# A change to a kernel

A Trainium2 kernel in Tile. Each change is traced through the code before it is run; then its result is given, and at the end why.

## The inputs

From the reference program:

~~~python
D_MODEL = 1024
BATCH = 1
SEQ = 1024
DEPTH = 2
N_A_LAYERS = DEPTH // 2
N_B_LAYERS = DEPTH - N_A_LAYERS
GDN_HEADS = 8
GDN_DK = 128
GDN_DV = 128
GDN_KDIM = GDN_HEADS * GDN_DK
GDN_VDIM = GDN_HEADS * GDN_DV
QKV_DIM = 2 * GDN_KDIM + GDN_VDIM
GDN_PROJ_DIM = QKV_DIM + GDN_VDIM + 2 * GDN_HEADS
CONV_WIDTH = 4
CHUNK = 64
SB_HEADS = 8
SB_DH = D_MODEL // SB_HEADS
SB_DIM = SB_HEADS * SB_DH
Q_BLOCK = 128
D_FF = -(-8 * D_MODEL // (3 * 256)) * 256
EPS = 1e-6
kernel_name = "yoco_gated_deltanet_stick_breaking"
_drawn_inputs = setup_inputs
def setup_inputs(seed: int = 0) -> dict:
    key = jax.random.key(seed)
    ks = jax.random.split(key, 17)
    f32 = jnp.float32
    def dense(k, shape, fan_in, scale=1.0):
        return jax.random.normal(k, shape, f32) * (scale * fan_in ** -0.5)
    def gain(k, shape):
        return 1.0 + 0.02 * jax.random.normal(k, shape, f32)
    out_scale = (2 * DEPTH) ** -0.5
    x = jax.random.normal(ks[0], (BATCH, SEQ, D_MODEL), f32)
    attn_norm = gain(ks[1], (DEPTH, D_MODEL))
    ffn_norm = gain(ks[2], (DEPTH, D_MODEL))
    gdn_w_in = dense(ks[3], (N_A_LAYERS, D_MODEL, GDN_PROJ_DIM), D_MODEL)
    gdn_conv_w = jax.random.normal(ks[4], (N_A_LAYERS, CONV_WIDTH, QKV_DIM), f32) * CONV_WIDTH ** -0.5
    gdn_a_log = jnp.log(jax.random.uniform(ks[5], (N_A_LAYERS, GDN_HEADS), f32, 1.0, 16.0))
    dt = jnp.exp(jax.random.uniform(ks[6], (N_A_LAYERS, GDN_HEADS), f32,
                                    math.log(1e-3), math.log(1e-1)))
    gdn_dt_bias = dt + jnp.log(-jnp.expm1(-dt))
    gdn_o_gain = gain(ks[7], (N_A_LAYERS, GDN_DV))
    gdn_w_out = dense(ks[8], (N_A_LAYERS, GDN_VDIM, D_MODEL), GDN_VDIM, out_scale)
    kv_norm = gain(ks[9], (D_MODEL,))
    w_kv = dense(ks[10], (D_MODEL, 2 * SB_DIM), D_MODEL)
    k_gain = gain(ks[11], (SB_DH,))
    sb_w_q = dense(ks[12], (N_B_LAYERS, D_MODEL, SB_DIM), D_MODEL)
    sb_q_gain = gain(ks[13], (N_B_LAYERS, SB_DH))
    sb_w_out = dense(ks[14], (N_B_LAYERS, SB_DIM, D_MODEL), SB_DIM, out_scale)
    ffn_w_gu = dense(ks[15], (DEPTH, D_MODEL, 2 * D_FF), D_MODEL)
    ffn_w_down = dense(ks[16], (DEPTH, D_FF, D_MODEL), D_FF, out_scale)
    return {"x": x, "attn_norm": attn_norm, "ffn_norm": ffn_norm,
            "gdn_w_in": gdn_w_in, "gdn_conv_w": gdn_conv_w, "gdn_a_log": gdn_a_log,
            "gdn_dt_bias": gdn_dt_bias, "gdn_o_gain": gdn_o_gain, "gdn_w_out": gdn_w_out,
            "kv_norm": kv_norm, "w_kv": w_kv, "k_gain": k_gain,
            "sb_w_q": sb_w_q, "sb_q_gain": sb_q_gain, "sb_w_out": sb_w_out,
            "ffn_w_gu": ffn_w_gu, "ffn_w_down": ffn_w_down}
def setup_inputs(seed=0):
    import zlib
    import numpy as np
    out = dict(_drawn_inputs(seed))
    spreads = {}
    factors = {'attn_norm': 5.203,
     'ffn_norm': 4.965,
     'gdn_o_gain': 8.0,
     'kv_norm': 23.269,
     'k_gain': 22.451,
     'sb_q_gain': 22.782}
    for name, (base, spread) in spreads.items():
        noise = np.random.default_rng([zlib.crc32(name.encode()), seed]).standard_normal(out[name].shape)
        drawn = base * np.exp(spread * noise) if base else spread * noise
        out[name] = __import__('jax').numpy.asarray(drawn.astype(out[name].dtype))
    for name, factor in factors.items():
        out[name] = (out[name] * factor).astype(out[name].dtype)
    return out
~~~

## The kernel

This version passes the check below. Parts that the changes do not touch are left out, as marked.

~~~python
from contextlib import ExitStack
import concourse.bass as bass
import concourse.tile as tile
from concourse import mybir
from concourse.masks import make_identity
from concourse._compat import with_exitstack
F32 = mybir.dt.float32
F32R = mybir.dt.float32r
U8 = mybir.dt.uint8
AF = mybir.ActivationFunctionType
ALU = mybir.AluOpType
AX = mybir.AxisListType
PSUM = bass.MemoryType.PSUM
DRAM = bass.MemoryType.DRAM
P = 128
EPS = 1e-6
# ... lines 17 to 38 left out
):
    nc = tc.nc
    act, dve, pool, pe, sp = nc.scalar, nc.vector, nc.gpsimd, nc.tensor, nc.sync
    x2, out2 = x[0], out[0]
    S, D = x2.shape
    NT = S // P
    KT = D // P
    H = gdn_a_log.shape[1]
    CW = gdn_conv_w.shape[1]
    NU = gdn_conv_w.shape[2] // P
    FF = ffn_w_down.shape[1]
    NF = FF // P
    HB = S // 2
    NTH = NT // 2
    DK = P
    def pool_(name, bufs=1, space=None):
        kw = {} if space is None else {"space": space}
        return ctx.enter_context(tc.tile_pool(name=name, bufs=bufs, **kw))
    cpool = pool_("cpool")
    main = pool_("main")
    pu = pool_("pu", 3, PSUM)
    pi = pool_("pi", 5, PSUM)
    dpool = pool_("dpool", 1, DRAM)
    def u_tile():
        return pu.tile([P, HB], F32, tag="u", name="ups")
    def i_tile(shape=(P, 4, P)):
        return pi.tile(list(shape), F32, tag="i", name="ips")
    def n_tile(shape=(P, S)):
        return main.tile(list(shape), F32, tag="n", name="n", bufs=4)
    def x_tile(dt=F32R):
        return main.tile([P, HB], dt, tag="x", name="x", bufs=4 * KT)
    def bc(ap, n=P):
        return ap.unsqueeze(2).broadcast_to([ap.shape[0], ap.shape[1], n])
    ident = cpool.tile([P, P], F32, name="ident")
    make_identity(nc, ident)
    ones = cpool.tile([P, 1], F32, name="ones")
# ... lines 75 to 80 stand in the diff
        hi = where.tile(shape, F32R, tag=tag, name=tag + "h", bufs=bufs)
        lo = where.tile(shape, F32R, tag=tag, name=tag + "l", bufs=bufs)
        act.copy(hi, raw)
# ... lines 84 to 90 stand in the diff
        return raw
    def col_unit(w2, c0, gain=None):
        raw = col_raw(w2, c0)
        if gain is not None:
            for k in range(0, KT, 2):
# ... lines 96 to 98 left out
    def row_unit(w2, r, tag, bufs, where):
        raw = raw_tile([P, D])
        sp.dma_start(raw, w2[r * P : (r + 1) * P, :])
        return split(raw, tag, bufs, where=where)
    def proj_steps(xT, w, take, m=P):
        for hf in range(2):
            yield from proj_half(xT, w, take, hf, m)
    def proj_half(xT, w, take, hf, m=P):
# ... lines 107 to 117 left out
        for hf in range(2):
# ... lines 119 to 129 left out
        def get(self):
            w = self.ready.pop(0)
            self.fill(1)
            return w
    def run(gen):
        for _ in gen:
            pass
    def proj(*args, **kw):
        run(proj_steps(*args, **kw))
    def merge(*streams):
        streams = [[g, max(total, 1), 0] for g, total in streams]
        while streams:
            st = min(streams, key=lambda v: v[2] / v[1])
            try:
                st[2] += next(st[0])
            except StopIteration:
                streams.remove(st)
    def part(gen, budget):
        while budget > 0:
            cost = next(gen, None)
            if cost is None:
# ... lines 151 to 167 stand in the diff
        def half(self, n=KT):
            if not self.todo:
                self.xT.append([])
                self.todo, self.hn = [(self.hn, kt) for kt in range(KT)], []
            for hn, kt in self.todo[:n]:
# ... lines 173 to 180 left out
                else:
                    g = self.gain[:, kt : kt + 1]
                    act.activation(xh, psf, AF.Copy, scale=g)
                    dve.scalar_tensor_tensor(xl, psf, g, xh, op0=ALU.mult, op1=ALU.subtract)
                self.xT[-1].append((xh, xl))
            self.todo = self.todo[n:]
# ... lines 187 to 194 stand in the diff
            hf, c = divmod(t, NTH)
            sl = slice(c * P, (c + 1) * P)
            for nh in range(2):
                ns = slice(nh * HB, (nh + 1) * HB)
                ps = u_tile()
                for i in range(n):
                    ah, al = hid[i][hf]
# ... lines 202 to 207 left out
    def out_load(oT, hd, n=S):
        raw = raw_tile([P, S])
        sp.dma_start(raw[:, :n], oT[hd][:, :n])
        return raw
    def out_hid(oT, heads, raws=None, last=None):
        hid = [[] for _ in heads]
        if raws is None:
            raws = [out_load(oT, hd, S if last is None or hd != heads[-1] else HB) for hd in heads]
        for hf in range(2):
# ... lines 217 to 225 left out
    def out_rows(w2, heads, hp=None):
        return [row_unit(w2, hd, "w", 4, main) if hp is None else row_unit(w2, hd, "wd", 8, hp) for hd in heads]
    def with_next(steps, fn, *args):
        out = []
        def gen():
            for i, cost in enumerate(steps):
                yield cost
                if i == NT - 1:
                    out.append(fn(*args))
        return out, gen()
    def add_into(acc):
        fresh = not acc
        def put(t, nh, ps):
            if fresh:
                if nh == 0:
                    acc.append([])
                acc[t].append(x_tile(F32))
                act.copy(acc[t][nh], ps)
            else:
                dve.tensor_tensor(acc[t][nh], acc[t][nh], ps, op=ALU.add)
        return put
    def add_rows(acc, src):
        def put(t, nh, ps):
            add(t, nh, ps)
            if nh == 0:
                rows[0] = n_tile()
                sp.dma_start(rows[0][:, :D], src[t * P : (t + 1) * P, :])
            pool.tensor_tensor(acc[t][nh], acc[t][nh], rows[0][:, nh * HB : (nh + 1) * HB], op=ALU.add)
        add, rows = add_into(acc), [None]
        return put
    def final_put(acc, h, done):
        def put(t, nh, ps):
            hs = h[t][:, nh * HB : (nh + 1) * HB]
            dve.tensor_tensor(hs, hs if acc is None else acc[t][nh], ps, op=ALU.add)
            done(t, nh, h[t])
        return put
# ... lines 262 to 268 stand in the diff
                parts = []
                def gate(hf, sl, ps):
                    act.activation(sg[:, sl], ps, AF.Silu)
# ... lines 272 to 279 stand in the diff
                if i == 0:
                    run(proj_two_steps(norm, [(col_unit(w_gu, 0), gate), (col_unit(w_gu, FF), up)]))
                else:
                    proj(norm.xT, col_unit(w_gu, i * P), gate)
                    proj(norm.xT, col_unit(w_gu, FF + i * P), up)
                hid.append(parts)
            ws = [row_unit(w_down, i, "wd", 8, hp) for i in range(f, f + n)]
            f += n
            run(down_steps(hid, ws, final_put(None, h, done if f == NF else lambda t, nh, ht: None)))
# ... lines 289 to 296 stand in the diff
        def load_x(t):
            sp.dma_start(xs[t], x2[t * P : (t + 1) * P, :])
        load_x(0)
        NR1 = CW * NU
# ... lines 301 to 303 left out
        for src in (attn_norm, ffn_norm, kv_norm, gdn_o_gain, k_gain, sb_q_gain):
# ... lines 305 to 307 left out
        for i, ap in enumerate(rows2):
            if i % 2 == 0:
                load_x(1 + i // 2)
            sp.dma_start(vec2[r0 : r0 + ap.shape[0]], ap)
# ... lines 312 to 318 stand in the diff
        for k, c in ((0, 0), (1, 32)):
            sp.dma_start(wab[:, :, c : c + H],
                         wi[:, c_ab + k * H : c_ab + (k + 1) * H].rearrange("(kt p) c -> p kt c", p=P))
        al8 = gp.tile([64, 2], F32, name="al8")
# ... lines 323 to 327 left out
        for t in range(NTH, NT):
            load_x(t)
        vps = i_tile((P, 2, P))
        pe.transpose(vps[:, 0, :NR1], vec1[0:NR1], ident[:NR1, :NR1])
        pe.transpose(vps[:, 1, :NR2], vec2[0:NR2], ident[:NR2, :NR2])
        convc = cpool.tile([P, NR1], F32, name="convc")
        gains = cpool.tile([P, NR2], F32, name="gains")
        dve.tensor_copy(convc, vps[:, 0, :NR1])
        dve.tensor_copy(gains, vps[:, 1, :NR2])
        def gain_cols(i, j, n):
            return gains[:, offs[i] + j * n : offs[i] + (j + 1) * n]
        g_attn = [gain_cols(0, j, KT) for j in range(2)]
        g_ffn = [gain_cols(1, j, KT) for j in range(2)]
        g_kv = gain_cols(2, 0, KT)
        g_k = gain_cols(4, 0, 1)
        og_half = cpool.tile([P, 1], F32, name="og_half")
        dve.tensor_scalar(og_half, gain_cols(3, 0, 1), 0.5, None, op0=ALU.mult)
        g_q = cpool.tile([P, 1], F32, name="g_q")
        dve.tensor_scalar(g_q, gain_cols(5, 0, 1), float(P) ** -0.5, None, op0=ALU.mult)
        norm = Norm(g_attn[0], False)
        xT = norm.xT
        for t in range(NTH):
            norm.tile(xs[t])
        ab_w = split(wab, "w", 4)
        norm.half()
        k0 = split(raw0, "w", 4)
        la = Lookahead(units[1:], lambda u: col_unit(wi, (first[u[1]] + u[0]) * P), 1)
# ... lines 355 to 361 stand in the diff
            pool.memset(v, 1.0)
            pool.affine_select(out=v, in_=v, pattern=[[-2 * b, P // (2 * b)], [0, n]], base=-lo,
                               channel_multiplier=1, compare_op=ALU.is_ge, fill=0.0)
            pool.affine_select(out=v, in_=v, pattern=[[2 * b, P // (2 * b)], [0, n]], base=hi,
                               channel_multiplier=-1, compare_op=ALU.is_ge, fill=0.0)
            return mf
        BB = 16
        NB = P // BB
        mdiag = gp.tile([P, NB, BB], F32, name="mdiag")
        dve.tensor_copy(mdiag.rearrange("p a b -> p (a b)"), block_mask(BB // 2, 0, BB - 1, slice(0, BB)))
        eye = gp.tile([P, BB], F32, name="eye")
        dve.tensor_reduce(eye, ident.rearrange("p (b j) -> p j b", j=BB), axis=AX.X, op=ALU.add)
        mlow16 = gp.tile([P, P], U8, name="mlow16")
        dve.tensor_copy(mlow16, block_mask(16, 16, 31, slice(0, 16)))
        e127 = half("et")[:, 0, :]
        pool.memset(e127, 1.0)
        pool.affine_select(out=e127, in_=e127, pattern=[[0, P]], base=-(P - 1), channel_multiplier=1,
                           compare_op=ALU.is_ge, fill=0.0)
        A8 = slice(32, 32 + H)
        act.activation(al8[A8, 0:1], al8[A8, 0:1], AF.Exp)
        dve.tensor_scalar(al8[A8, 0:1], al8[A8, 0:1], -1.0, None, op0=ALU.mult)
        cmask = y_tile()[:64]
        dve.memset(cmask, 1.0)
        dve.memset(cmask.rearrange("p (c s) -> p c s", s=P)[:, :, 0:1], 0.0)
# ... lines 386 to 391 left out
        def conv_take(u):
# ... lines 393 to 395 left out
            def take(hf, sl, ps):
                if hf == 0:
                    pool.memset(xr[:, 0 : CW - 1], 0.0)
                act.copy(xr[:, CW - 1 + sl.start : CW - 1 + sl.stop], ps)
                ys = y[:, sl]
# ... lines 401 to 412 stand in the diff
            return sz, take
        def small(tag, bufs=4):
            return gp.tile([P, 4], F32, tag=tag, name=tag, bufs=bufs)
        def transpose4(src):
            ps = i_tile()
            for j in range(4):
                pe.transpose(ps[:, j, :], src(j), ident)
            return ps
        def row_squares(out_, ps):
            for j in range(4):
                junk = gp.tile([P, P], F32, tag="junk", name="junk", bufs=2)
                act.activation(junk, ps[:, j, :], AF.Square, accum_out=out_[:, j : j + 1])
        def mm4(lhs, rhs):
            ps = i_tile()
            for j in range(4):
                pe.matmul(ps[:, j, :], lhs[:, j, :], rhs[:, j, :], start=True, stop=True)
            return ps
# ... lines 430 to 490 stand in the diff
            yield 436
# ... lines 492 to 538 stand in the diff
                    pe.matmul(p3[lo, j, hi], p1[hi, j, lo], um[hi, j, hi], start=True, stop=True)
                if hi.stop == 64:
                    for j in range(4):
                        pe.matmul(p3[hi, j, lo], um[hi, j, hi], p1[hi, j, lo], start=True, stop=True)
                    dve.tensor_copy(tm[hi, :, lo], p3[hi, :, lo])
# ... lines 544 to 562 stand in the diff
            for j in range(4):
                c = 4 * hf + j
                if state[0] is None:
                    r = vb[:, j, :]
                else:
# ... lines 568 to 581 stand in the diff
                    ns = gp.tile([P, P], F32, tag="st", name="st", bufs=2)
                    if state[0] is None:
                        dve.tensor_copy(ns, sps)
                    else:
                        dve.scalar_tensor_tensor(ns, state[0], egl[:, c, hd : hd + 1], sps, op0=ALU.mult, op1=ALU.add)
# ... lines 587 to 594 stand in the diff
            dve.scalar_tensor_tensor(ro, ro, 1.0 / P, qe, op0=ALU.mult, op1=ALU.add)
            pool.tensor_tensor(ro, ro, mhalf, op=ALU.pow)
            dve.tensor_tensor(ot, ot, bc(ro), op=ALU.mult)
            pend.append((hd, hf, ot))
            yield 1
        pend, last_og = [], [None]
        def gated_out():
            if not pend:
                return 0
            hd, hf, ot = pend.pop(0)
            otps = transpose4(lambda j: ot[:, j, :])
            og = main.tile([P, 4, P], F32, tag="og", name="og")
            ogf = og.rearrange("p a b -> p (a b)")
            dve.scalar_tensor_tensor(ogf, otps.rearrange("p a b -> p (a b)"), og_half, ys[hd, "z"][hf],
                                     op0=ALU.mult, op1=ALU.mult)
            if (hd, hf) != (H - 1, 1):
                sp.dma_start(oT0[hd, :, hf * HB : (hf + 1) * HB], ogf)
            last_og[0] = ogf
            return 436
        def unit_steps(n):
            for _ in range(n):
                if not units:
                    return
                hd, nm = units[0]
                units.pop(0)
                w = la.get()
                ys[hd, nm], take = z_take() if nm == "z" else conv_take(first[nm] + hd)
                yield from proj_steps(xT, w, take)
        ys[units.pop(0)], take0 = conv_take(first["k"])
# ... lines 624 to 627 left out
        act.activation(sp2, sp2, AF.Exp, scale=-1.0)
# ... lines 629 to 634 left out
        for c in range(NT):
            pe.transpose(cps[:, c, :], rows[:, c * P : (c + 1) * P], ident[:64, :64])
        cols = half("kd").rearrange("p a (b c) -> p (a b) c", c=64)
        act.copy(cols, cps)
# ... lines 639 to 645 stand in the diff
        act.activation(egl, glps, AF.Exp)
# ... lines 647 to 659 stand in the diff
            yield from unit_steps(len(units) - 1)
            w2 = gdn_w_out[0]
            ws = out_rows(w2, groups[0][:1])
            raws = [out_load(oT0, hd) for hd in groups[0]]
            yield from unit_steps(1)
            hid = out_hid(oT0, groups[0], raws)
            ws += out_rows(w2, groups[0][1:])
            for i in range(3):
# ... lines 668 to 671 left out
                if i < 2:
                    hid, ws = out[0], out_rows(w2, groups[i + 1])
        fill = filler()
        def late():
            yield 2000
            yield gated_out()
# ... lines 678 to 684 stand in the diff
        run(part(fill, 4500))
        gated_out()
    def mixer_tail(groups, oT, w2, acc, hp, done, before=(), last=None):
        h = [hp.tile([P, D], F32, tag="h", name="h", bufs=NT) for _ in range(NT)]
        for g in groups:
            final = g is groups[-1]
            hid, ws = out_hid(oT, g, None, last if final else None), out_rows(w2, g, hp)
# ... lines 692 to 695 left out
    hsp = dpool.tile([S, D], F32, name="hsp")
    with tc.tile_pool(name="ffn0", bufs=1) as hp:
        norm = Norm(g_ffn[0])
# ... lines 699 to 705 left out
        xT = norm1.xT
    oT1 = dpool.tile([H, P, S], F32, name="oT1")
    with tc.tile_pool(name="sba", bufs=1) as ap_:
        tc.keep_in_program_order(act.preload_act_table_set("natural_log_exp_and_others"))
# ... lines 710 to 716 stand in the diff
        def with_posts(gen):
            for cost in gen:
                clock[0] += cost
                yield cost
                while posts and posts[0][0] <= clock[0]:
                    _, fn, args = posts.pop(0)
                    yield fn(*args)
        def flush():
            while posts:
                _, fn, args = posts.pop(0)
                fn(*args)
        def transpose_half(f, hf):
            tps = i_tile()
            for j in range(4):
# ... lines 731 to 741 stand in the diff
            return z_tile("z") if hd == 0 else n_tile()
        def q_take(hd):
            hi, lo = sb_tile("q", "qh"), sb_tile("q", "ql")
            ss = ap_.tile([P, NT], F32, tag="ssq", name="ssq", bufs=2)
            f = f_tile(hd)
            def norm(hf):
                row_norm(ss[:, 4 * hf : 4 * hf + 4], transpose_half(f, hf))
                return 436
            def take(hf, sl, ps):
                act.copy(f[:, sl], ps)
                act.activation(hi[:, sl], ps, AF.Copy, scale=g_q)
                dve.scalar_tensor_tensor(lo[:, sl], ps, g_q, hi[:, sl], op0=ALU.mult, op1=ALU.subtract)
                post(POST, norm, hf)
# ... lines 755 to 762 left out
                ss = ap_.tile([P, 4], F32, tag="ss", name="ss", bufs=4)
# ... lines 764 to 777 left out
            def take(hf, sl, ps):
                act.copy(f[:, sl], ps)
                post(POST, norm, hf)
            return take
        def v_take(hd):
# ... lines 783 to 791 left out
            def take(hf, sl, ps):
                act.copy(f[:, sl], ps)
# ... lines 794 to 805 stand in the diff
                zps = i_tile((P, 512))
                pe.matmul(zps[:, :n], qh[:, ts_], kh[:, ss_], start=True, stop=False)
                pe.matmul(zps[:, :n], qh[:, ts_], kl[:, ss_], start=False, stop=False)
                pe.matmul(zps[:, :n], ql[:, ts_], kh[:, ss_], start=False, stop=True)
# ... lines 810 to 824 stand in the diff
            pr, b = divmod(tb, 2)
            if b == 0:
                ats[hd, pr] = [ap_.tile([P, NT, 2 * P], F32R, tag="att", name="att" + n, bufs=4) for n in "hl"]
            ath, atl = ats[hd, pr]
# ... lines 829 to 838 left out
        def sb_values(hd, pr):
# ... lines 840 to 854 left out
            if pr == NT // 2 - 1:
                sp.dma_start(oT1[hd], of)
        def sb_order():
            blocks = [(hd, tb) for hd in range(H) for tb in range(NT)]
# ... lines 859 to 866 stand in the diff
                    hd, tb = blocks[k - 3]
                    yield at_, sb_values(hd, tb // 2)
# ... lines 869 to 872 left out
        src = {"q": (sb_w_q[0], 0, g_attn[1]), "k": (w_kv, 0, g_kv), "v": (w_kv, H, g_kv)}
        units = [(hd, n) for hd in range(H) for n in "kqv"]
        la1 = Lookahead(units, lambda u: col_unit(src[u[1]][0], (src[u[1]][1] + u[0]) * P, src[u[1]][2]))
        def qkv_steps(hd):
            yield from with_posts(head_all(hd))
        def head_all(hd):
            takes = [k_take, q_take, v_take]
            if hd == 0:
# ... lines 881 to 903 stand in the diff
        h = mixer_tail(groups[2:], oT1, sb_w_out[0], acc, hp, norm.row, fill)
        ffn(h, norm, ffn_w_gu[1], ffn_w_down[1], hp,
            lambda t, nh, ht: sp.dma_start(out2[t * P : (t + 1) * P, nh * HB : (nh + 1) * HB],
                                           ht[:, nh * HB : (nh + 1) * HB]))
# ... lines 908 to 910 left out
def kernel(**inputs):
# ... lines 912 to 918 left out
    for name in _INS:
        a = _np.ascontiguousarray(inputs[name])
        arrays[f"in_{name}_dram"] = a
        args.append(nc.dram_tensor(f"in_{name}_dram", a.shape, _mybir.dt.from_np(a.dtype), kind="ExternalInput").ap())
    for i, (shape, dtype) in enumerate(_OUTS):
        dt = _mybir.dt.from_np(_np.dtype(dtype))
        args.append(nc.dram_tensor(f"out_{i}_dram", shape, dt, kind="ExternalOutput").ap())
# ... lines 926 to 930 left out
~~~

## The check

Each version is built for the chip and then run in the instruction-level simulator with its race detector on. The run must end, and the outputs must be finite and agree with the reference within bounds. A version can fail by a data race, a semaphore race, a deadlock, NaN or inf, wrong values, a read of memory that it has not written, or a refusal by the build. The simulator fills memory that was never written with NaN and refuses most reads of bytes that still belong to an earlier tile. Tile gives a tile its slot at its first write; tiles of one tag take their slots in the order in which the code first writes them, while other ready work may be reordered; a deadlock over slots is found when the kernel is built.

## Change 1, to the kernel above

~~~diff
--- before.py
+++ after.py
@@ -75,6 +75,8 @@
     pool.memset(ones, 1.0)
     mhalf = cpool.tile([P, 4], F32, name="mhalf")
     pool.memset(mhalf, -0.5)
+    phalf = cpool.tile([P, 4], F32, name="phalf")
+    pool.memset(phalf, 0.5)
     def split(raw, tag, bufs, shape=None, where=None):
         shape = list(raw.shape) if shape is None else shape
         where = main if where is None else where
@@ -84,7 +86,7 @@
         dve.tensor_tensor(lo, raw, hi, op=ALU.subtract)
         return hi, lo
     def raw_tile(shape):
-        return main.tile(shape, F32, tag="raw", name="raw", bufs=2)
+        return main.tile(shape, F32, tag="raw", name="raw", bufs=3)
     def col_raw(w2, c0):
         raw = raw_tile([P, KT, P])
         sp.dma_start(raw, w2[:, c0 : c0 + P].rearrange("(kt p) c -> p kt c", p=P))
@@ -151,17 +153,22 @@
                 return
             budget -= cost
             yield cost
+    SCL = 'dada'
+    ROW1 = eval('{7:2,8:1,9:1,10:1,11:1,12:1,13:1}')
+    ROW = eval('{8:2,9:1,10:1,11:1,12:1,13:1,14:1}')
     class Norm:
         def __init__(self, gain, odd_act=True):
             self.gain, self.odd_act, self.xT, self.hn, self.todo = gain, odd_act, [], [], []
         def tile(self, ht):
             n = n_tile()
             ss = main.tile([P, 1], F32, tag="nss", name="nss", bufs=4)
-            act.activation(n, ht, AF.Square, accum_out=ss)
-            pool.tensor_scalar(ss, ss, 1.0 / D, EPS, op0=ALU.mult, op1=ALU.add)
-            pool.tensor_tensor(ss, ss, mhalf[:, 0:1], op=ALU.pow)
-            if self.odd_act and len(self.hn) % 2:
+            act.activation(n, ht, AF.Square, scale=float(D) ** -0.5, accum_out=ss)
+            pool.scalar_tensor_tensor(ss, ss, EPS, mhalf[:, 0:1], op0=ALU.add, op1=ALU.pow)
+            e = SCL[len(self.hn) % 4] if self.odd_act else "d"
+            if e == "a":
                 act.activation(n, ht, AF.Copy, scale=ss)
+            elif e == "p":
+                pool.tensor_scalar(n, ht, ss, None, op0=ALU.mult)
             else:
                 dve.tensor_scalar(n, ht, ss, None, op0=ALU.mult)
             self.hn.append(n)
@@ -187,8 +194,9 @@
         def row(self, t, nh, ht):
             if nh == 1:
                 self.tile(ht)
-            if (t, nh) in ((NTH - 1, 1), (NTH, 0)):
-                self.half(KT // 2)
+            k = (ROW if self.gain is not None else ROW1).get(2 * t + nh, 0)
+            if k:
+                self.half(k)
     def down_steps(hid, w, put):
         n = len(hid)
         for t in range(NT):
@@ -262,7 +270,7 @@
     def ffn(h, norm, w_gu, w_down, hp, done):
         f = 0
         while f < NF:
-            n = 3 if (NF - f) % 3 == 0 or NF - f > 4 else 2
+            n = 2 if (NF - f) % 3 else 3
             hid = []
             for i in range(f, f + n):
                 sg = n_tile()
@@ -272,8 +280,8 @@
                 def up(hf, sl, ps):
                     s = sg[:, sl]
                     dve.tensor_tensor(s, s, ps, op=ALU.mult)
-                    ah = hp.tile([P, HB], F32R, tag="hid", name="hidh", bufs=18)
-                    al = hp.tile([P, HB], F32R, tag="hid", name="hidl", bufs=18)
+                    ah = hp.tile([P, HB], F32R, tag="hid", name="hidh", bufs=16)
+                    al = hp.tile([P, HB], F32R, tag="hid", name="hidl", bufs=16)
                     act.copy(ah, s)
                     dve.tensor_tensor(al, s, ah, op=ALU.subtract)
                     parts.append((ah, al))
@@ -289,8 +297,9 @@
     oT0 = dpool.tile([H, P, S], F32, name="oT0")
     gcd = dpool.tile([H, S], F32, name="gcd")
     with tc.tile_pool(name="gdn", bufs=1) as gp:
-        def half(tag, bufs=2):
-            return gp.tile([P, 4, P], F32, tag=tag, name=tag, bufs=bufs)
+        HALVES = {"et": 3, "kd": 3, "tmp": 3, "sz": 3, "tm": 1, "ot": 1}
+        def half(tag):
+            return gp.tile([P, 4, P], F32, tag=tag, name=tag, bufs=HALVES.get(tag, 2))
         def y_tile():
             return gp.tile([P, S], F32, tag="y", name="y", bufs=7)
         xs = [y_tile() for _ in range(NT)]
@@ -312,7 +321,7 @@
             offs.append(r0)
             r0 += ap.shape[0]
         NR2 = r0
-        wab = half("sz", 3).rearrange("p a (b c) -> p (a b) c", c=64)
+        wab = half("sz").rearrange("p a (b c) -> p (a b) c", c=64)
         dve.memset(wab, 0.0)
         wi = gdn_w_in[0]
         c_ab = 4 * H * P
@@ -355,7 +364,7 @@
         for t in range(NTH, NT):
             norm.tile(xs[t])
         def block_mask(b, lo, hi, cols):
-            mf = half("a")[:, 0, :]
+            mf = half("p1")[:, 0, :]
             pool.memset(mf, 0.0)
             v = mf.rearrange("p (j r) -> p j r", r=2 * b)[:, :, cols]
             n = v.shape[2]
@@ -401,12 +410,12 @@
                 dve.tensor_scalar(ys, xr[:, sl], w[0], None, op0=ALU.mult)
                 for j in range(1, CW):
                     dve.scalar_tensor_tensor(ys, xr[:, j + sl.start : j + sl.stop], w[j], ys, op0=ALU.mult, op1=ALU.add)
-                th = half("tmp", 3).rearrange("p a b -> p (a b)")
+                th = half("tmp").rearrange("p a b -> p (a b)")
                 act.activation(th, ys, AF.Tanh, scale=0.5)
                 dve.scalar_tensor_tensor(ys, th, 1.0, ys, op0=ALU.add, op1=ALU.mult)
             return y, take
         def z_take():
-            sz = [half("sz", 3).rearrange("p a b -> p (a b)") for _ in range(2)]
+            sz = [half("sz").rearrange("p a b -> p (a b)") for _ in range(2)]
             def take(hf, sl, ps):
                 act.activation(sz[hf], ps, AF.Tanh, scale=0.5)
                 dve.scalar_tensor_tensor(sz[hf], sz[hf], 1.0, ps, op0=ALU.add, op1=ALU.mult)
@@ -430,61 +439,71 @@
         def mbc(m):
             return m.unsqueeze(1).broadcast_to([P, 4, P])
         ys, st = {}, {}
-        def prep_steps(hd, hf):
-            yk, yv, yq = (ys[hd, n] for n in "kvq")
+        LV, CH, VN = [float(v) for v in '700,360,360'.split(',')]; GAP, D1 = [float(v) for v in '300,200'.split(',')]
+        def of_half(hf, t):
+            return t[:, hf * HB : (hf + 1) * HB].rearrange("p (a b) -> p a b", b=P)
+        def prep_k_steps(hd, hf):
             cs = slice(4 * hf, 4 * hf + 4)
-            fs = slice(hf * HB, (hf + 1) * HB)
-            def hv(t):
-                return t[:, fs].rearrange("p (a b) -> p a b", b=P)
-            k4, v4, q4 = hv(yk), hv(yv), hv(yq)
-            gb = half("gb", 2)
-            sp.dma_start(gb.rearrange("p a b -> p (a b)"), gcd[hd, fs].partition_broadcast(P))
-            df = half("tmp", 3)
+            k4 = of_half(hf, ys[hd, "k"])
+            gb = half("gb")
+            sp.dma_start(gb.rearrange("p a b -> p (a b)"), gcd[hd, hf * HB : (hf + 1) * HB].partition_broadcast(P))
+            df = half("tmp")
             dve.tensor_tensor(df, gb, bc(gcc[:, cs, hd]), op=ALU.subtract)
-            a = half("a")
-            pool.affine_select(out=a, in_=df, pattern=[[0, 4], [-1, P]], base=-1, channel_multiplier=1,
-                               compare_op=ALU.is_ge, fill=30000.0)
-            act.activation(a, a, AF.Exp, scale=-1.0)
-            yield 1
-            kps = transpose4(lambda j: k4[:, j, :])
-            rk, r2, bp, bg = small("rk"), small("r2"), small("bp"), small("bg")
-            row_squares(rk, kps)
-            dve.tensor_scalar(rk, rk, 4.0 * EPS, None, op0=ALU.add)
-            dve.reciprocal(r2, rk)
-            dve.tensor_tensor(bp, r2, nb[:, cs, hd], op=ALU.mult)
-            yield 436
-            gps = mm4(k4, k4)
-            for j in range(4):
-                dve.scalar_tensor_tensor(a[:, j, :], gps[:, j, :], bp[:, j : j + 1], a[:, j, :],
-                                         op0=ALU.mult, op1=ALU.mult)
-            kd = half("kd")
-            dve.tensor_tensor(kd, kps, bc(ekd[:, cs, hd]), op=ALU.mult)
-            yield 872
-            am = half("tmp", 3)
-            pool.tensor_tensor(am.rearrange("p a (b j) -> p a b j", j=BB), a.rearrange("p a (b j) -> p a b j", j=BB),
-                               mdiag.unsqueeze(1).broadcast_to([P, 4, NB, BB]), op=ALU.mult)
-            ad = gp.tile([P, 4, BB], F32, tag="ad", name="ad", bufs=2)
-            dve.tensor_reduce(ad, am.rearrange("p a (b j) -> p a j b", j=BB), axis=AX.X, op=ALU.add)
-            adv = dpool.tile([P, 4 * BB], F32, tag="adr", name="adr", bufs=2)
-            sp.dma_start(adv, ad.rearrange("p a b -> p (a b)"))
-            ab = gp.tile([P, BB, 4, BB], F32, tag="ab", name="ab", bufs=2)
-            abf = ab.rearrange("p s c j -> p (s c j)")
-            for b in range(NB):
-                src = adv[b * BB : (b + 1) * BB, :].rearrange("s x -> (s x)")
-                sp.dma_start(abf[b * BB : (b + 1) * BB, :], src.partition_broadcast(BB))
-            yield gated_out()
             et = half("et")
             pool.affine_select(out=et, in_=df, pattern=[[0, 4], [1, P]], base=0, channel_multiplier=-1,
                                compare_op=ALU.is_ge, fill=-30000.0)
             act.activation(et, et, AF.Exp)
             act.activation(gb, gb, AF.Exp)
-            dve.tensor_tensor(bg, r2, nbeg[:, cs, hd], op=ALU.mult)
-            pool.tensor_tensor(rk, rk, mhalf, op=ALU.pow)
-            pool.tensor_tensor(rk, rk, hb[:, cs, hd], op=ALU.mult)
-            aps = transpose4(lambda j: a[:, j, :])
+            yield 1
+            kps = transpose4(lambda j: k4[:, j, :])
+            rk, bp, bn = small("rk"), small("bp"), small("bn")
+            row_squares(rk, kps)
+            dve.tensor_scalar(rk, rk, 4.0 * EPS, None, op0=ALU.add)
+            dve.reciprocal(bp, rk)
+            dve.tensor_tensor(bn, bp, nb[:, cs, hd], op=ALU.mult)
+            pool.tensor_tensor(rk, rk, phalf, op=ALU.pow)
+            pool.tensor_scalar(rk, rk, -0.5, None, op0=ALU.mult)
+            yield 436
+            gps = mm4(k4, k4)
             at = half("at")
-            act.copy(at, aps)
-            yield 436
+            for j in range(4):
+                dve.scalar_tensor_tensor(at[:, j, :], gps[:, j, :], bn[:, j : j + 1], et[:, j, :],
+                                         op0=ALU.mult, op1=ALU.mult)
+            kd = half("kd")
+            dve.tensor_tensor(kd, kps, bc(ekd[:, cs, hd]), op=ALU.mult)
+            yield 872
+            am = half("tmp")
+            pool.tensor_tensor(am.rearrange("p a (b j) -> p a b j", j=BB), at.rearrange("p a (b j) -> p a b j", j=BB),
+                               mdiag.unsqueeze(1).broadcast_to([P, 4, NB, BB]), op=ALU.mult)
+            yield D1
+            ad = gp.tile([P, 4, BB], F32, tag="ad", name="ad", bufs=2)
+            dve.tensor_reduce(ad, am.rearrange("p a (b j) -> p a j b", j=BB), axis=AX.X, op=ALU.add)
+            adv = dpool.tile([P, 4 * BB], F32, tag="adr", name="adr", bufs=2)
+            sp.dma_start(adv, ad.rearrange("p a b -> p (a b)"))
+            ab = gp.tile([P, BB, 4, BB], F32, tag="ab", name="ab", bufs=1)
+            abf = ab.rearrange("p s c j -> p (s c j)")
+            for b in range(NB):
+                src = adv[b * BB : (b + 1) * BB, :].rearrange("s x -> (s x)")
+                sp.dma_start(abf[b * BB : (b + 1) * BB, :], src.partition_broadcast(BB))
+            st[hd, hf] = (k4, gb, et, rk, bn, at, kd, ab)
+            yield 1
+        def prep_steps(hd, hf):
+            k4, gb, et, rk, bn, at, kd, ab = st[hd, hf]
+            v4, q4 = of_half(hf, ys[hd, "v"]), of_half(hf, ys[hd, "q"])
+            t16 = gp.tile([P, 4, BB], F32, tag="tc", name="tc", bufs=2)
+            pool.tensor_copy(t16, eye.unsqueeze(1).broadcast_to([P, 4, BB]))
+            pr = gp.tile([P, 4, BB], F32, tag="pr", name="pr", bufs=2)
+            for s_ in range(BB - 1):
+                r_ = slice(s_ + 1, BB)
+                pool.tensor_tensor(pr[:, :, r_], ab[:, s_, :, r_],
+                                   t16[:, :, s_ : s_ + 1].broadcast_to([P, 4, BB - 1 - s_]), op=ALU.mult)
+                pool.tensor_tensor(t16[:, :, r_], t16[:, :, r_], pr[:, :, r_], op=ALU.add)
+            um = half("um")
+            pool.tensor_tensor(um.rearrange("p a (b j) -> p a b j", j=BB), t16.unsqueeze(2).broadcast_to([P, 4, NB, BB]),
+                               mdiag.unsqueeze(1).broadcast_to([P, 4, NB, BB]), op=ALU.mult)
+            qd = half("qd")
+            pool.tensor_tensor(qd, q4, gb, op=ALU.mult)
+            yield 1
             vps_ = transpose4(lambda j: v4[:, j, :])
             vb = half("vb")
             dve.tensor_tensor(vb, vps_, bc(rk), op=ALU.mult)
@@ -492,47 +511,35 @@
             kqps = mm4(k4, q4)
             dve.tensor_tensor(et, kqps, et, op=ALU.mult)
             yield 872
+            yield gated_out()
             qps = transpose4(lambda j: q4[:, j, :])
             qe = small("qe")
             row_squares(qe, qps)
             dve.tensor_scalar(qe, qe, EPS * DK, 4.0 * EPS * EPS * DK, op0=ALU.mult, op1=ALU.add)
+            st[hd, hf] = (k4, at, kd, vb, qd, et, bn, qe, um)
             yield 436
-            t16 = gp.tile([P, 4, BB], F32, tag="tc", name="tc", bufs=2)
-            pool.tensor_copy(t16, eye.unsqueeze(1).broadcast_to([P, 4, BB]))
-            pr = gp.tile([P, 4, BB], F32, tag="pr", name="pr", bufs=2)
-            for s_ in range(BB - 1, 0, -1):
-                pool.tensor_tensor(pr[:, :, :s_], ab[:, s_, :, :s_], t16[:, :, s_ : s_ + 1].broadcast_to([P, 4, s_]),
-                                   op=ALU.mult)
-                pool.tensor_tensor(t16[:, :, :s_], t16[:, :, :s_], pr[:, :, :s_], op=ALU.add)
-            tm = half("tm", 1)
-            pool.tensor_tensor(tm.rearrange("p a (b j) -> p a b j", j=BB), t16.unsqueeze(2).broadcast_to([P, 4, NB, BB]),
-                               mdiag.unsqueeze(1).broadcast_to([P, 4, NB, BB]), op=ALU.mult)
-            qd = half("qd")
-            pool.tensor_tensor(qd, q4, gb, op=ALU.mult)
-            st[hd, hf] = (k4, at, kd, vb, qd, et, bg, qe, tm)
-            yield 1
         state = [None]
         def scan_steps(hd, hf):
-            k4, at, kd, vb, qd, et, bg, qe, tm = st.pop((hd, hf))
-            um = half("um")
+            k4, at, kd, vb, qd, et, bn, qe, um = st.pop((hd, hf))
+            tm = half("tm")
             umf, tmf = um.rearrange("p a b -> p (a b)"), tm.rearrange("p a b -> p (a b)")
-            dve.transpose(umf, tmf)
+            dve.transpose(tmf, umf)
             yield 1
             p1ps = mm4(at, tm)
             p1 = half("p1")
             act.copy(p1, p1ps)
-            yield 872
+            yield LV
             p2 = mm4(um, p1)
             dve.copy_predicated(tm, mbc(mlow16), p2)
             dve.transpose(umf, tmf)
-            yield 872
+            yield LV
             pairs = [(slice(b, b + 32), slice(b + 32, b + 64)) for b in (0, 64)]
             p1ps, p1 = i_tile(), half("p1")
             for lo, hi in pairs:
                 for j in range(4):
                     pe.matmul(p1ps[hi, j, lo], at[lo, j, hi], tm[lo, j, lo], start=True, stop=True)
                 act.copy(p1[hi, :, lo], p1ps[hi, :, lo])
-            yield 640
+            yield LV
             p3 = i_tile()
             for lo, hi in pairs:
                 for j in range(4):
@@ -544,19 +551,19 @@
                     act.copy(um[lo, :, hi], p3[lo, :, hi])
                 else:
                     dve.tensor_copy(um[lo, :, hi], p3[lo, :, hi])
-            yield 850
+            yield LV
             lo, hi = slice(0, 64), slice(64, P)
             p1ps = i_tile()
             for j in range(4):
                 pe.matmul(p1ps[hi, j, lo], at[lo, j, hi], tm[lo, j, lo], start=True, stop=True)
             p1 = half("p1")
             act.copy(p1[hi, :, lo], p1ps[hi, :, lo])
-            yield 472
+            yield LV
             p3 = i_tile()
             for j in range(4):
                 pe.matmul(p3[lo, j, lo], p1[hi, j, lo], um[hi, j, hi], start=True, stop=True)
             act.copy(um[lo, :, hi], p3[lo, :, lo])
-            yield 472
+            yield LV
             if hf == 0:
                 state[0] = None
             ops = i_tile()
@@ -568,14 +575,14 @@
                     rps = i_tile((P, P))
                     pe.matmul(rps, k4[:, j, :], state[0], start=True, stop=True)
                     r = gp.tile([P, P], F32, tag="r", name="r", bufs=2)
-                    dve.scalar_tensor_tensor(r, rps, bg[:, j : j + 1], vb[:, j, :], op0=ALU.mult, op1=ALU.add)
+                    dve.scalar_tensor_tensor(r, rps, eg[:, c, hd : hd + 1], vb[:, j, :], op0=ALU.mult, op1=ALU.add)
                     pe.matmul(ops[:, j, :], qd[:, j, :], state[0], start=True, stop=False)
-                    yield 436
+                    yield CH
                 vnps = i_tile((P, P))
                 pe.matmul(vnps, um[:, j, :], r, start=True, stop=True)
                 vn = gp.tile([P, P], F32, tag="vn", name="vn", bufs=2)
-                dve.tensor_copy(vn, vnps)
-                yield 218
+                dve.tensor_scalar(vn, vnps, bn[:, j : j + 1], None, op0=ALU.mult)
+                yield VN
                 if c < NT - 1:
                     sps = i_tile((P, P))
                     pe.matmul(sps, kd[:, j, :], vn, start=True, stop=True)
@@ -587,8 +594,8 @@
                 pe.matmul(ops[:, j, :], et[:, j, :], vn, start=state[0] is None, stop=True)
                 if c < NT - 1:
                     state[0] = ns
-                yield 436
-            ot = half("ot", 1)
+                yield CH
+            ot = half("ot")
             act.copy(ot, ops)
             ro = small("ro")
             row_squares(ro, ops)
@@ -639,7 +646,7 @@
         beta, gc = cols[:, :, 0:H], cols[:, :, 32 : 32 + H]
         def col_tile(nm):
             return gp.tile([P, NT, H], F32, name=nm)
-        gcc, nb, hb, nbeg, ekd, egl = (col_tile(n) for n in ("gcc", "nb", "hb", "nbeg", "ekd", "egl"))
+        gcc, nb, eg, ekd, egl = (col_tile(n) for n in ("gcc", "nb", "eg", "ekd", "egl"))
         dve.tensor_copy(gcc, gc)
         glps = i_tile((P, NT, H))
         pe.matmul(glps.rearrange("p a b -> p (a b)"), e127, gcc.rearrange("p a b -> p (a b)"), start=True, stop=True)
@@ -647,13 +654,17 @@
         dve.tensor_tensor(ekd, glps, gcc, op=ALU.subtract)
         act.activation(ekd, ekd, AF.Exp)
         dve.tensor_scalar(nb, beta, -1.0, None, op0=ALU.mult)
-        dve.tensor_scalar(hb, beta, 0.5, None, op0=ALU.mult)
-        act.activation(nbeg, gcc, AF.Exp)
-        dve.tensor_tensor(nbeg, nbeg, nb, op=ALU.mult)
-        PREP, SCAN, UNIT = 3600, 7500, 10272
-        run(unit_steps(2))
-        merge((prep_steps(0, 0), PREP), (unit_steps(2), 2 * UNIT))
+        act.activation(eg, gcc, AF.Exp)
+        FRONT = float('1'); PREP, SCAN = [int(v) for v in '4200,8000'.split(',')]; UNIT=10272
+        merge((prep_k_steps(0, 0), 3000), (unit_steps(2), 2 * UNIT))
         items = [(hd, hf) for hd in range(H) for hf in range(2)]
+        def next_steps(k):
+            if k < len(items):
+                yield from prep_steps(*items[k])
+            yield GAP
+            if k + 1 < len(items):
+                yield from prep_k_steps(*items[k + 1])
+        merge((next_steps(0), PREP), (unit_steps(2), 2 * UNIT))
         groups = [(0, 1), (2, 3), (4, 5), (6, 7)]
         acc = []
         def filler():
@@ -678,7 +689,7 @@
         for k, it in enumerate(items):
             streams = [(scan_steps(*it), SCAN), (part(fill, 2 * UNIT), 2 * UNIT)]
             if k + 1 < len(items):
-                streams.append((prep_steps(*items[k + 1]), PREP))
+                streams.append((next_steps(k + 1), PREP))
             else:
                 streams.append((late(), 4 * UNIT))
             merge(*streams)
@@ -710,7 +721,7 @@
         def sb_tile(tag, nm):
             return ap_.tile([P, S], F32R, tag=tag, name=nm, bufs=4 if tag != "v" else 3)
         posts, clock = [], [0]
-        POST, SCALE, BACK = 3000, 1500, 2000
+        POST, SCALE, BACK = [int(v) for v in '3000,2000,3000'.split(',')]
         def post(delay, fn, *args):
             posts.append((clock[0] + delay, fn, args))
             posts.sort(key=lambda p: p[0])
@@ -731,11 +742,10 @@
                 pe.transpose(tps[:, j, :], f[:, hf * HB + j * P : hf * HB + (j + 1) * P], ident)
             return tps
         def row_norm(s_, tps):
-            sq = ap_.tile([P, 4, P], F32, tag="sq", name="sq", bufs=2)
-            act.activation(sq, tps, AF.Square)
+            sq = main.tile([P, 4, P], F32, tag="og", name="sq")
+            act.activation(sq, tps, AF.Square, scale=float(P) ** -0.5)
             dve.tensor_reduce(s_, sq, axis=AX.X, op=ALU.add)
-            pool.tensor_scalar(s_, s_, 1.0 / P, EPS, op0=ALU.mult, op1=ALU.add)
-            pool.tensor_tensor(s_, s_, mhalf, op=ALU.pow)
+            pool.scalar_tensor_tensor(s_, s_, EPS, mhalf, op0=ALU.add, op1=ALU.pow)
         def z_tile(tag):
             return ap_.tile([P, S], F32, tag=tag, name=tag, bufs=3 if tag == "z" else 2)
         def f_tile(hd):
@@ -794,12 +804,15 @@
                 post(POST, rows, hf)
             return take
         qkv, zs, ats, ofs = {}, {}, {}, {}
-        def sb_weights(hd, tb):
+        WR, *PRE = [int(v) for v in '4,1,9'.split(',')]
+        chains = {}
+        def sb_logs(hd, tb, later):
             (qh, ql, qs), (kh, kl) = qkv[hd, "q"], qkv[hd, "k"]
             w = (tb + 1) * P
             ts_ = slice(tb * P, (tb + 1) * P)
             z, l = z_tile("z"), z_tile("l")
             sc = qs[:, tb : tb + 1]
+            next(later, None)
             for s0 in range(0, w, 512):
                 n = min(512, w - s0)
                 ss_ = slice(s0, s0 + n)
@@ -810,15 +823,24 @@
                 act.activation(l[:, ss_], zps[:, :n], AF.Abs, scale=sc)
                 dve.tensor_scalar(z[:, ss_], zps[:, :n], sc, None, op0=ALU.mult)
                 yield 3 * max(107, n * 0.417)
+                next(later, None)
+            run(later)
             act.activation(l[:, :w], l[:, :w], AF.Exp, scale=-1.0)
             act.activation(l[:, :w], l[:, :w], AF.Ln, bias=1.0)
+            chains[hd, tb] = (z, l)
+        def sb_weights(hd, tb):
+            z, l = chains.pop((hd, tb))
+            w = (tb + 1) * P
+            ts_ = slice(tb * P, (tb + 1) * P)
             dve.scalar_tensor_tensor(l[:, :w], z[:, :w], 0.0, l[:, :w], op0=ALU.max, op1=ALU.add)
             for v, fill in ((l[:, ts_], 0.0), (z[:, ts_], -1e30)):
                 pool.affine_select(out=v, in_=v, pattern=[[-1, P]], base=-1, channel_multiplier=1,
                                    compare_op=ALU.is_ge, fill=fill)
+            yield 1
             rv = l[:, :w][:, ::-1]
             dve.tensor_tensor_scan(rv, rv, rv, 0.0, op0=ALU.add, op1=ALU.bypass)
             dve.tensor_tensor(z[:, :w], z[:, :w], l[:, :w], op=ALU.subtract)
+            yield 1
             act.activation(z[:, :w], z[:, :w], AF.Exp)
             zs[hd, tb] = z
         def sb_transpose(hd, tb):
@@ -859,8 +881,8 @@
             n = len(blocks)
             for k in range(n + 3):
                 at_ = blocks[min(k, n - 1)][0]
-                if k < n:
-                    yield at_, sb_weights(*blocks[k])
+                later = sb_weights(*blocks[k - 1]) if 1 <= k < n + 1 else iter(())
+                yield at_, sb_logs(*blocks[k], later) if k < n else later
                 if 2 <= k < n + 2:
                     yield at_, sb_transpose(*blocks[k - 2])
                 if k >= 3 and blocks[k - 3][1] % 2:
@@ -881,23 +903,40 @@
                 yield from proj_two_steps(norm1, [(la1.ready.pop(0), takes.pop(0)(hd)) for _ in range(2)])
                 la1.fill(2)
             for take in takes:
-                yield from proj_steps(xT, la1.get(), take(hd))
-        ATT, QKV = 22000, 35000
+                last = hd == H - 1 and take is takes[-1]
+                for i, cost in enumerate(proj_steps(xT, la1.get(), take(hd))):
+                    yield cost
+                    if last and i in PRE:
+                        next(fill)
+        ATT, QKV = [int(v) for v in '24000,35000'.split(',')]
+        groups = [(0, 1), (2, 3), (4, 5), (6, 7)]
+        acc = []
+        def tail():
+            g0, g1 = groups[:2]
+            w2 = sb_w_out[0]
+            raws = [out_load(oT1, hd) for hd in g0]
+            ws = out_rows(w2, g0[:1])
+            yield 0
+            hid = out_hid(oT1, g0, raws)
+            ws += out_rows(w2, g0[1:])
+            yield 0
+            ws1 = []
+            def with_rows(steps):
+                for i, cost in enumerate(steps):
+                    yield cost
+                    if i == WR:
+                        ws1.extend(row_unit(w2, hd, tag, 4, ap_) for hd, tag in zip(g1, "kq"))
+            out, steps = with_next(down_steps(hid, ws, add_into(acc)), out_hid, oT1, g1)
+            yield from with_rows(steps)
+            yield from down_steps(out[0], ws1, add_rows(acc, hsp))
+        fill = tail()
         run(qkv_steps(0))
         flush()
-        groups = [(0, 1), (2, 3), (4, 5), (6, 7)]
         for hd in range(H):
             if hd + 1 < H:
                 merge((sb_steps(hd), ATT), (qkv_steps(hd + 1), QKV))
             else:
                 flush()
-                acc = []
-                def tail():
-                    hid, ws = out_hid(oT1, groups[0]), out_rows(sb_w_out[0], groups[0])
-                    out, steps = with_next(down_steps(hid, ws, add_into(acc)), out_hid, oT1, groups[1])
-                    yield from steps
-                    yield from down_steps(out[0], out_rows(sb_w_out[0], groups[1]), add_rows(acc, hsp))
-                fill = tail()
                 merge((sb_steps(hd), ATT), (part(fill, 3 * UNIT), 3 * UNIT))
     with tc.tile_pool(name="ffn1", bufs=1) as hp:
         norm = Norm(g_ffn[1])
~~~

### Trace

1. The hunks in order.
 - `phalf` [P,4] added in `cpool`; tag "raw" 2 to 3 slots.
 - `Norm.tile`: scale moved into Square, pool `scalar_tensor_tensor` for add and pow; `SCL`. `Norm.row`: `half` spread by `ROW`/`ROW1`.
 - `ffn`: group sizes; tag "hid" 18 to 16.
 - gdn: `half` takes slots from `HALVES`; masks move from "a" to "p1".
 - `prep_steps` split into `prep_k_steps` and `prep_steps`; tags "et", "kd" 3, "ab" 1, "a" gone; `um` in prep, `tm` in scan.
 - scan: `eg` replaces `bg`, `vn` scaled by `bn`; column tiles `hb`, `nbeg` go.
 - Item loop: `next_steps` prepares k two items ahead.
 - `row_norm`: `sq` in main's tag "og".
 - `sb_weights` split into `sb_logs` and `sb_weights`.
 - `tail` starts earlier and puts rows in `ap_` tags "k" and "q".

2. Norm arithmetic. Square with scale D**-0.5 accumulates sum(x²)/D; then `(ss + EPS) pow -0.5` is the old value. `mhalf[:, 0:1]` matches [P,1], and in `row_norm` `mhalf` matches [P,4]. All operands are SBUF, so the Trainium skill's ban on GpSimd in PSUM is kept, and the pool already ran `pow`. "dada" indexed by `len(self.hn) % 4` gives ACT at 1 and 3, as before; no "p" occurs.

3. Does `row` consume each `todo` fully? `ROW` sums 2+6=8 over keys 8..14, `ROW1` 2+6=8 over keys 7..13. At key 7 tile 3 is appended before `half(2)`, so four tiles are captured. At key 9 `self.tile` appends to the fresh `self.hn`, while `todo` keeps the old list. Both finish before key 15.

4. Slots of "n" (4) there: n(4)'s first write stands at key 9, the last reads of n(0..3) at key 14 (13 for `ROW1`). Is that a cycle? The remaining transposes need n(0..3), PSUM and "x" slots, and `put` needs u tiles and h. None needs n(4). The blocked Square waits while other ready work goes on; then n(4..7) take the slots. It costs time only.

5. FFN: D_FF=2816, NF=22. NF-f runs 22 (2), 20 (2), 18, 15, ..., 3 (3 each), summing to 22. A group of 3 holds 3·2·2=12 hid tiles, below 16. The next group's writes stand after the `down_steps` that free them.

6. Space in the FFN phase, bytes per partition. main: raw 12288, n 16512, x 65536, w 16384, og 2048, nss 128. hp: h 32768, wd 32768, hid 32768. cpool: ident 512, ones 32, mhalf 32, phalf 32, convc 384, gains 192, og_half 32, g_q 32. The sum is 212448 against about 212,800. Raw's +4096 is paid by hid's -4096, so only `phalf` is new, against some 400 spare. gdn: +4096 raw, +2048 et, +2048 kd, -4096 a, -4096 ab, less a column tile: not larger. sba: +4096 raw, -4096 from the two `sq` slots, plus `phalf`.

7. GDN algebra. `et[s,t]` = exp(gc_t-gc_s) for t>=s, else 0. `at[s,t]` = (k_s·k_t)·bn_s·et, bn=-beta/rk. Before, beta/rk sat on the row t; now it sits on column s. With u=(beta/rk)·w the system is w_t + sum_s k_t·k_s·e·(beta_s/rk_s)·w_s = sqrt(rk)·v/2 - e^g·kS. `rk` becomes -0.5·sqrt(rk), so `vb` is the negated v term; `r` adds `eg`·kS; `vn` = bn·(T r) restores the sign. It agrees with the old u' in magnitude and sign.

8. `at` now carries a diagonal; can it leak? In the 16-block solve, `r_ = slice(s_ + 1, BB)` uses only j>s; widths 15 at s_=0, 8 at s_=7, 1 at s_=14 match `BB - 1 - s_`. A row x with x=e+x·at gives (I-at)^-1, which is `um`. `dve.transpose(tmf, umf)` gives `tm` since the 16-blocks lie inside 32-blocks. In `p2` only rows 16..31, columns 0..15 of each 32 are taken, T11·A10·T00 with no diagonal block. The 32 and 64 levels read `at[lo, j, hi]`. No leak.

9. Operands: `gps` is the one PSUM input of the `at` instruction, `rps` of `r`, `vnps` of `vn`; `eg[:, c, hd : hd + 1]` and `bn[:, j : j + 1]` are [P,1] fp32. `et` feeds `at` before `prep_steps` overwrites it. `ab` is read in full only where the partition broadcasts wrote it; its layout [s,c,j] is unchanged.

10. Slots with preparation two ahead. During scan k, `prep_k(k+2)` runs: et and kd hold k, k+1, k+2 in 3; `bn` three of 4; gb(k+1) is last used for `qd` before gb(k+2); ab(k+1) is read before ab(k+2) in the same generator. "at" has 2: at(k+2) needs at(k) free. Its last read follows about 2801 of SCAN 8000 (35%); at(k+2) stands beyond 2500 of PREP 4200 (about 60%). Even reversed, at(k)'s matmuls need nothing from at(k+2). um has two (k, k+1), tm one per scan.

11. Are the inputs ready? The old code read k, v, q after two units, so those are v0 and q0. `prep_k(0,0)` needs only k0, set by `take0` (its run is left out). The second merge makes z0 and k1; item 0's look-ahead (1,0) reads k1, item 1's prep reads v1, q1 made in item 0, item 2's look-ahead reads k2 made in item 1. The k, v and q tiles in y peak at 3+3=6, within its 7 slots. `gated_out` stands around 31% of the stream, before the second new sz half at about 50%. Last item: `k + 1 < len(items)` stops the look-ahead.

12. Attention chain. At k, `later` is `sb_weights(blocks[k-1])`, whose `chains` entry was stored by the finished `sb_logs`. `run(later)` completes it, so `zs[k-2]` exists when `sb_transpose(k-2)` runs. z: k, k-1, k-2 in 3; l: k, k-1 in 2. At k=64 `later` is yielded alone; at k=0 it is empty. `sq` is [P,4,P] in og's single slot: Square, then reduce, then free.

13. `tail`. raws take 2 and one row load 1, of 3 raw slots; oT1 heads 0 and 1 were stored long before. w slots free as the q and then v projections end, neither needing `tail`. ws1 takes 2 of 4 slots in "k" and 2 in "q"; head 6's q/k are finished at that merge and head 7 holds two of each.

14. Is ws1 read after `ap_` closes? Two down passes of two heads cost about 2·2·UNIT, if the omitted yield counts its 96 matmuls at 214. The budget is 3·UNIT, and `fill` is handed on to `mixer_tail` inside "ffn1". So about one UNIT of matmuls probably reads "k"/"q" tiles after the `with`. Releases depend on all accessors of a tile, recorded over the whole trace, so hp's reuse of those bytes would wait; ws1's readers need only "x", "n" and u tiles, which gives no cycle. Whether the builder objects to a tile named after its pool's exit is not shown; the cost and mixer lines are left out.

15. Weighing: arithmetic, slot counts, space and operands close. The riskiest new access is ws1 in `ap_`, closed only by the release depending on every accessor; next is n(4) before n(0..3) are drained, closed by `self.todo` holding the old list with no need of n(4). No certain fault stands, and the forecast is that the version passes, with the pool lifetime as the reservation.

Verdict before the run: it passes the check (chance of passing: 75 in 100).

### Result

The version was refused by the build.

~~~text
ValueError: I-133: Engine Pool is invalid for TensorScalarPtr instruction. Must be DVE. A scalar_tensor_tensor runs only on the Vector engine (DVE), and the compiler refuses the program. Use nc.vector.scalar_tensor_tensor
  line 966, in kernel: yoco_kernel(tc, *args)
  line 359, in yoco_kernel: norm.tile(xs[t])
  line 166, in tile: pool.scalar_tensor_tensor(ss, ss, EPS, mhalf[:, 0:1], op0=ALU.add, op1=ALU.pow)
~~~

## Trying a fix

The message refuses the instruction built by `pool.scalar_tensor_tensor` at line 166, in `Norm.tile`: a `scalar_tensor_tensor` becomes a TensorScalarPtr instruction, which this build admits only on the Vector engine. Lines 359 and 966 are its callers, and the first `norm.tile(xs[t])` already reaches it. The change set it off by fusing the add of `EPS` and the power into one Pool instruction. Step 2 checked memory spaces and shapes, but took earlier use of `pow` on Pool as cover for a different instruction. `row_norm` has the same slip and would be refused next. A repair has to supply (ss + EPS) to the power -0.5 with accepted forms. The passing kernel ran an immediate `tensor_scalar` and then `tensor_tensor` with `mhalf` on Pool; moving the fused call to Vector would rest on an untried `pow` there.

~~~diff
--- before.py
+++ after.py
@@ -164,5 +164,6 @@
             ss = main.tile([P, 1], F32, tag="nss", name="nss", bufs=4)
             act.activation(n, ht, AF.Square, scale=float(D) ** -0.5, accum_out=ss)
-            pool.scalar_tensor_tensor(ss, ss, EPS, mhalf[:, 0:1], op0=ALU.add, op1=ALU.pow)
+            pool.tensor_scalar(ss, ss, EPS, None, op0=ALU.add)
+            pool.tensor_tensor(ss, ss, mhalf[:, 0:1], op=ALU.pow)
             e = SCL[len(self.hn) % 4] if self.odd_act else "d"
             if e == "a":
@@ -746,5 +747,6 @@
             act.activation(sq, tps, AF.Square, scale=float(P) ** -0.5)
             dve.tensor_reduce(s_, sq, axis=AX.X, op=ALU.add)
-            pool.scalar_tensor_tensor(s_, s_, EPS, mhalf, op0=ALU.add, op1=ALU.pow)
+            pool.tensor_scalar(s_, s_, EPS, None, op0=ALU.add)
+            pool.tensor_tensor(s_, s_, mhalf, op=ALU.pow)
         def z_tile(tag):
             return ap_.tile([P, S], F32, tag=tag, name=tag, bufs=3 if tag == "z" else 2)
~~~

Both printed Pool uses of the refused form go, and the two instructions in their place have forms that the passing kernel or the change already uses on Pool. The mean is still formed by the scale inside Square, so the values stay as traced. No tile, slot or byte is added. The build stopped early, so a later fault may still show, above all the `ws1` tiles of `ap_` read after that pool closes. That reservation lowers the chance. Chance of passing: 75 in 100.

The patched version passed the check.

The patched version passed the check, so the build accepts the split form in both `Norm.tile` and `row_norm`, and the version is correct in the simulator; it was not run on a chip. The patch cures the fault. It gives up only the fusion of the add and the power into one Pool instruction; the scale stays inside Square. The message shows that the call in `Norm.tile` had to go. The refused build never reached the one in `row_norm`, but that was the same Pool method and falls under the same rule.

## Why change 1 failed

The rule that decides comes from the message: `scalar_tensor_tensor` runs only on the Vector engine, and the compiler refuses the program otherwise. Before the change the add went through an immediate `pool.tensor_scalar` and the power through `pool.tensor_tensor`, two forms that the build accepts on Pool, and the printed `scalar_tensor_tensor` calls were all on `dve`.

On a chip. The build refuses this version, so no program exists and nothing reaches a chip.

The trace in hindsight. Step 2 visited the exact line and passed it. It tested shape, memory and the PSUM ban, then added that the pool already ran `pow`. Step 9 went through operands again, on Vector instructions, and never asked which engines accept each new method. Step 15 then counted the operands as closed and found no certain fault, which was false because of the line that step 2 had passed.

The printed code held a clue: every printed `scalar_tensor_tensor` in the kernel before the change is called on `dve`, while the printed Pool calls are `tensor_tensor`, `tensor_scalar`, `memset` and `affine_select`, and `tensor_copy`. That pattern is a warning and not proof; the rule itself is the builder's.

The byte total of 212448 in step 6 recounts correctly. The reservation of step 14, `ws1` in `ap_` read after the pool closes, is not what the message reports. The patched version keeps that code and passed, so whatever accesses the tail makes there drew no objection from the build or the simulator. Whether the reads really run past the pool's exit still rests on lines left out.

To carry over. When a change issues an instruction on an engine that did not run it before, by fusing others or by moving it, check that the engine accepts that instruction, separately from operand shapes, memories and the ALU operation. Here `scalar_tensor_tensor` is accepted only on the Vector engine.
